# Completion waits for the output stores in a hand-synchronised softmax, and the critical sections that hold them

A Trainium2 kernel in Tile, reviewed for correctness before it was run.

## The reference

~~~python
import numpy as np
def setup_inputs():
    batch, seq, dim = 32, 512, 1024
    return {
        "x": np.random.randn(batch, seq, dim).astype(np.float32),
        "temperature": 0.5,
    }
def reference(x: np.ndarray, temperature: float) -> np.ndarray:
    scaled = x / temperature
    shifted = scaled - np.max(scaled, axis=-1, keepdims=True)
    exp_x = np.exp(shifted)
    return (exp_x / np.sum(exp_x, axis=-1, keepdims=True)).astype(np.float32)
import numpy as _np_drawn
_drawn = setup_inputs
def setup_inputs():
    _np_drawn.random.seed(252008210)
    return _drawn()
~~~

## The kernel before

This version passed the check below.

~~~python
from contextlib import ExitStack
import concourse.bass as bass
import concourse.tile as tile
from concourse import bass_utils, mybir
from concourse._compat import with_exitstack
SLOTS = 4
ROWS = 8
GROUP = 4
@with_exitstack
def kernel_body(
    ctx: ExitStack,
    tc: tile.TileContext,
    x: bass.AP,
    temperature: bass.AP,
    out: bass.AP,
):
    nc = tc.nc
    f32 = mybir.dt.float32
    scale = 1.0 / float(temperature)
    extreme = mybir.AluOpType.max if scale > 0 else mybir.AluOpType.min
    P = 128
    xf = x.flatten_outer_dims()
    of = out.flatten_outer_dims()
    n, d = xf.shape
    turns = n // (P * ROWS * SLOTS)
    assert turns * P * ROWS * SLOTS == n and ROWS % GROUP == 0
    xv = xf.rearrange("(t s p k) d -> s p t (k d)", s=SLOTS, p=P, k=ROWS)
    ov = of.rearrange("(t s p k) d -> s p t (k d)", s=SLOTS, p=P, k=ROWS)
    pool = ctx.enter_context(tc.tile_pool(name="data", bufs=1))
    ring = pool.tile([P, SLOTS, ROWS, d], f32, name="ring")
    top = pool.tile([P, ROWS], f32, name="top")
    bias = pool.tile([P, ROWS], f32, name="bias")
    sums = pool.tile([P, ROWS], f32, name="sums")
    recip = pool.tile([P, ROWS], f32, name="recip")
    loaded = [tc.alloc_semaphore(f"loaded{s}") for s in range(SLOTS)]
    stored = [tc.alloc_semaphore(f"stored{s}") for s in range(SLOTS)]
    topped, biased, summed, inverted, scaled = (
        tc.alloc_semaphore(name)
        for name in ("topped", "biased", "summed", "inverted", "scaled")
    )
    def take(engine, sem, count=1):
        engine.wait_ge(sem, count).then_inc(sem, -count)
    starts = range(0, ROWS, GROUP)
    def maximum(s, a):
        nc.vector.tensor_reduce(
            out=top[:, a : a + GROUP],
            in_=ring[:, s, a : a + GROUP, :],
            axis=mybir.AxisListType.X,
            op=extreme,
        ).then_inc(topped, 1)
        take(nc.vector, topped)
        nc.vector.tensor_scalar_mul(
            bias[:, a : a + GROUP], in0=top[:, a : a + GROUP], scalar1=-scale
        ).then_inc(biased, 1)
    def exponential(s, a):
        take(nc.scalar, biased)
        for r in range(a, a + GROUP):
            ins = nc.scalar.activation(
                ring[:, s, r, :],
                ring[:, s, r, :],
                mybir.ActivationFunctionType.Exp,
                bias=bias[:, r : r + 1],
                scale=scale,
                accum_out=sums[:, r : r + 1],
            )
        ins.then_inc(summed, 1)
    def divide(s, a):
        take(nc.vector, summed)
        nc.vector.reciprocal(recip[:, a : a + GROUP], sums[:, a : a + GROUP]).then_inc(
            inverted, 1
        )
        take(nc.vector, inverted)
        for r in range(a, a + GROUP):
            ins = nc.vector.tensor_scalar_mul(
                ring[:, s, r, :], in0=ring[:, s, r, :], scalar1=recip[:, r : r + 1]
            )
        if a == starts[-1]:
            ins.then_inc(scaled, 1)
    with tc.tile_critical():
        for t in range(turns):
            for s in range(SLOTS):
                if t > 0:
                    nc.sync.wait_ge(stored[s], 16 * t)
                nc.sync.dma_start(
                    out=ring[:, s].rearrange("p k d -> p (k d)"), in_=xv[s][:, t, :]
                ).then_inc(loaded[s], 16)
        with nc.vector.Fori(0, turns):
            for s in range(SLOTS):
                take(nc.vector, loaded[s], 16)
                for a in starts:
                    maximum(s, a)
                for a in starts:
                    divide(s, a)
        with nc.scalar.Fori(0, turns) as t:
            for s in range(SLOTS):
                for a in starts:
                    exponential(s, a)
                take(nc.scalar, scaled)
                nc.scalar.dma_start(
                    out=ov[s][:, bass.ds(t, 1), :],
                    in_=ring[:, s].rearrange("p k d -> p (k d)").unsqueeze(1),
                ).then_inc(stored[s], 16)
        for s in range(SLOTS):
            nc.sync.wait_ge(stored[s], 16 * turns)
_INS = ['x', 'temperature']
_OUTS = [((32, 512, 1024), 'float32')]
_NUMBERS = {'temperature': 0.5}
def kernel(**inputs):
    import numpy as _np
    import concourse.bacc as _bacc
    import concourse.tile as _tile
    from concourse import mybir as _mybir
    from concourse.bass_utils import run_bass_kernel_spmd as _run
    nc = _bacc.Bacc("TRN2", target_bir_lowering=False, num_devices=1)
    arrays, args = {}, []
    for name in _INS:
        if name in _NUMBERS:
            args.append(_NUMBERS[name])
            continue
        a = _np.ascontiguousarray(inputs[name])
        if a.dtype.kind in "iu":
            a = a.astype(_np.int64)
        arrays[f"in_{name}_dram"] = a
        args.append(nc.dram_tensor(f"in_{name}_dram", a.shape, _mybir.dt.from_np(a.dtype), kind="ExternalInput").ap())
    for i, (shape, dtype) in enumerate(_OUTS):
        dt = _mybir.dt.from_np(_np.dtype(dtype))
        args.append(nc.dram_tensor(f"out_{i}_dram", shape, dt, kind="ExternalOutput").ap())
    with _tile.TileContext(nc) as tc:
        kernel_body(tc, *args)
    r = _run(nc, [arrays], core_ids=[0])
    got = tuple(r.results[0][f"out_{i}_dram"] for i in range(len(_OUTS)))
    return got[0]
~~~

## The change

The kernel computes a temperature softmax over 16384 rows of 1024 with a four-slot SBUF ring, hand-written semaphores, and separate programs for SP, VectorE and ScalarE. The change ends the main critical section once the last store has been issued. The waits for the stores go into a second, SP-only critical section, where each wait names through `synchronizes` the ring slot whose traffic it closes. The scheduler can then place these waits behind the main section from the declared access to `ring`.

~~~diff
--- before.py
+++ after.py
@@ -99,10 +99,11 @@
                 nc.scalar.dma_start(
                     out=ov[s][:, bass.ds(t, 1), :],
                     in_=ring[:, s].rearrange("p k d -> p (k d)").unsqueeze(1),
                 ).then_inc(stored[s], 16)
+    with tc.tile_critical():
         for s in range(SLOTS):
-            nc.sync.wait_ge(stored[s], 16 * turns)
+            nc.sync.wait_ge(stored[s], 16 * turns, synchronizes=[nc.sync.lower_ap(ring[:, s])])
 _INS = ['x', 'temperature']
 _OUTS = [((32, 512, 1024), 'float32')]
 _NUMBERS = {'temperature': 0.5}
 def kernel(**inputs):
~~~

## The check

The check is the build for the chip, then a run in the instruction-level simulator with its race detector on. The run must end, and the outputs must be finite and agree with the reference within bounds. The ways it can end:

A. it passes
B. a data race: two accesses to the same memory (SBUF, PSUM or DRAM) that nothing orders, a PSUM bank conflict among them
C. a semaphore race: a wait that different increments can meet, or an increment or clear that is not ordered with a wait and can change what the wait sees
D. deadlock or hang: instructions wait on each other for ever, whether the build finds the cycle, the simulator stops, or the run times out
E. NaN or inf turns up in an output or on the way
F. wrong values: finite, but they differ from the reference by more than the check allows
G. a read of memory that was never written or still holds another tile's data, or an access out of bounds
H. the build refuses the kernel: no space, an operand or instruction that the hardware rules do not allow, or a check of the builder such as low-precision accumulation
I. the chip stops the program with an error

## The review, before the run

**Order of the two critical sections.** This is where the change can break. If the second section ran first on SP, `wait_ge(stored[s], 16 * turns)` would stand ahead of the loads, and no store would ever be issued. A bare semaphore wait touches no tile, so only the schedule would keep it in place. Here each wait carries `synchronizes=[nc.sync.lower_ap(ring[:, s])]`. If that list counts as an access, the second section depends on the first, which reads and writes `ring` throughout. If it is not counted, both sections are ready at once and the first has the earlier program position. SP runs in order, so the loads precede the waits in both cases.

**Can the first section end without the waits?** SP ends after its sixteenth load is issued. VectorE ends after its fourth trip. ScalarE ends after issuing its sixteenth store. None of the three needs the second section in order to finish, so a dependency of the second on the first closes no cycle. The last stores may be in flight at the boundary, but nothing after it writes `ring`.

**Counts on `stored[s]`.** `turns` is 16384 / (128·8·4) = 4. Each slot gets four stores of 16, which makes 64. The load waits are 16, 32 and 48, and the final wait is 64. No `take` lowers `stored`, and nothing in the kernel clears it between the sections. Load t waits for store t-1, and store t follows load t through `loaded`, VectorE and `scaled`. So one slot never has two stores in flight. The Trainium skill's DMA page warns that two DMAs sharing a semaphore can satisfy an intermediate count early. Here each multiple of 16 belongs to exactly one store.

**`loaded[s]`.** It gains 16 per load and VectorE takes 16. The next load waits for the previous store, which comes after that take. Safe.

**`topped`, `biased`, `summed`, `inverted`, `scaled`.** Each slot has two groups, so `biased` and `summed` move twice per slot. VectorE may post both `biased` before ScalarE takes one, and ScalarE may likewise post both `summed`. Producer and consumer are each in order. `scaled` moves once per slot, after the second group. None of this is altered.

**Small tiles.** `bias` for the next slot is written only after both `summed` takes of the current one. `sums` is rewritten only after a later `biased`, and VectorE posts that after its `reciprocal`. The read-after-write of `top` and of `recip` on VectorE each has a semaphore take. Unchanged.

**Output.** All four slot waits remain on SP before the body ends, so the kernel cannot finish with a store still in flight. `out` is written once per row and never read.

**Lifetime.** `ring` is allocated from a pool that closes after the second section. The tile is live when `lower_ap(ring[:, s])` names it, and the loads have written it. If the race detector treats the named range as an access, the wait on the final store orders it. That store follows the load, the exponentials and the scaling of the same slot.

**Shapes, space, numerics.** The ring takes 4·8·1024·4 = 128 KiB per partition, below the roughly 208 KiB that the skill's SBUF page gives as usable. The scale is 2 and the bias is -2·max, so every exponent is at most 0 and every sum is at least about 1. Arithmetic and layouts are untouched.

**Least trusted place.** The `synchronizes=[nc.sync.lower_ap(ring[:, s])]` argument deserves the least trust. The builder must accept a lowered access pattern of a tile whose address is still symbolic. It must also accept a critical section whose last stores are awaited only in the next one, with SP's part now ending in a `dma_start`. A refusal there would be H. A badly derived cross-section wait would appear as C or D. The code gives no concrete ground for any of these.

Chances: A 0.63, B 0.07, C 0.07, D 0.08, E 0.01, F 0.01, G 0.02, H 0.10, I 0.01.

Forecast: A

## The result

The version passed the check.

## An earlier try

An earlier version of this change deadlocked:

~~~text
DeadlockException: Deadlock detected!
  line 128, in kernel: with _tile.TileContext(nc) as tc:
~~~

From that version to this one:

~~~diff
--- before.py
+++ after.py
@@ -100,8 +100,9 @@
                     out=ov[s][:, bass.ds(t, 1), :],
                     in_=ring[:, s].rearrange("p k d -> p (k d)").unsqueeze(1),
                 ).then_inc(stored[s], 16)
-    for s in range(SLOTS):
-        nc.sync.wait_ge(stored[s], 16 * turns, synchronizes=[nc.sync.lower_ap(ring[:, s])])
+    with tc.tile_critical():
+        for s in range(SLOTS):
+            nc.sync.wait_ge(stored[s], 16 * turns, synchronizes=[nc.sync.lower_ap(ring[:, s])])
 _INS = ['x', 'temperature']
 _OUTS = [((32, 512, 1024), 'float32')]
 _NUMBERS = {'temperature': 0.5}
~~~

## Why

**What the change keeps.** The loads, the loops, the arithmetic and the hand-written semaphores are the same lines as in the version before, which passed. The four final waits have moved from the end of the main critical section into a second one, and each now carries `synchronizes=[nc.sync.lower_ap(ring[:, s])]`.

**Where the waits must stand on SP.** In code order the holder comes first. SP issues the loads in the first critical section, and ScalarE issues the stores there. The waiter, `nc.sync.wait_ge(stored[s], 16 * turns, ...)`, comes last.

A store follows `take(nc.scalar, scaled)`. The increment of `scaled` follows VectorE's `take(nc.vector, loaded[s], 16)`, and that needs SP's load. A final wait placed on SP ahead of the loads would therefore block the loads that its own count depends on. In code order there is no cycle, because no engine needs the second section to finish the first.

**What the earlier try decides.** It had the same waits, the same counts, the same `synchronizes` list and the same place in the text. Only `with tc.tile_critical():` around them was missing. It ended in `DeadlockException: Deadlock detected!` at `with _tile.TileContext(nc) as tc:`, and with the wrapper the kernel passes.

Neither the declared access to `ring` nor the position after the main section was enough for loose waits. The wrapper is what makes the difference. A critical section is scheduled as one unit, and the declared access to `ring` gives that unit a possible dependency on the first section, which uses `ring` throughout.

**The counts.** `turns` is 16384 / (128·8·4) = 4. Each slot's store runs four times and adds 16 each time, so `stored[s]` ends at 64, the value the final wait asks for. Nothing lowers `stored`: `take` is applied only to the other semaphores. The load waits are at 16, 32 and 48, and each admits the next load of that slot, so one slot never has two stores in flight.

A final count of 80 would never be reached. A count of 48 would let SP go on with the last store of a slot possibly unfinished. Neither was run.

**The boundary between the sections.** Stores may still be in flight when the first section's instructions have all been issued. No later line writes `ring`, and the pool stays open until the body returns. All four slots are waited for before that, so `out` is complete.

**What the evidence does not settle.** The message names only the `with` line. It does not say which instructions waited on each other in the earlier try. A loose wait put ahead of the loads on SP fits, but a conflict in how the scheduler treats loose waits beside a critical section is not excluded.

No run shows the second critical section without `synchronizes`, so it is open whether that list is needed for this pass. It is also open whether Tile orders the sections by it, by program position or by both.

## On a chip

The simulator pass leaves open whether the chip's `Exp` stays inside the check's bounds. The Trainium skill's page on ScalarE activation tables (ScalarE: Activation LUTs) gives a measured error of up to 165 ULP for inputs in [1, 2) and, computed from the tables, up to 187 ULP over [-10, 10]. The exponents here are at most 0, and the bounds of the check are not printed. No chip run is shown.

## The review in hindsight

The forecast was right. The steps that carried it were the second and the third: the main section finishes without the waits, so a second section behind it closes no cycle, and 16 · 4 = 64 matches the four stores of a slot.

One step was weaker than it was written. The review said that if the list is not counted "both sections are ready at once and the first has the earlier program position", and concluded that "the loads precede the waits in both cases". That takes program position as a guarantee, while Tile may reorder ready work.

The earlier try had the waits in the same place with the same list and deadlocked. The review named the hazard, a wait ahead of the loads on SP, but did not ask what `with tc.tile_critical():` around the four waits contributed. It placed the least trust in whether the builder accepts `synchronizes` and DMAs that are awaited in a later section, and both were accepted. The wrapper was the part that decided between the two versions.

## What to carry to other kernels

When hand-written semaphore waits are moved out of a Tile critical section, check what keeps them behind the instructions that feed them on the same engine. In the runs above, waits with a declared tile access but no critical section of their own deadlocked at the build, and the same waits inside a second `tc.tile_critical()` passed. Trace the wait's count back to the instructions it depends on: if the engine that holds the wait also issues some of them, the wait must stand behind them in that engine's queue.
